# Transformer block pair: latent attention, SwiGLU, stick-breaking attention, mixture of experts

A Trainium2 kernel in raw Bass, and a series of changes to it. Each change is traced through the code, then its result is given.

The kernel streams every weight matrix except `router` through `raw`, a ring of 11 units of two halves each, loaded by the sync engine and counted on `landed`. The scalar engine copies each half, times a norm gain where `gain_of` gives one, into the six-slot ring `whi`; the vector engine writes the remainder into `wlo`. The tensor engine multiplies with both parts and counts consumed halves on `used`, so `hi_made`, `lo_made` and `used` order each slot from filling to reuse. The SwiGLU layers run group by group through `ffn`, and the expert layer repeats `ffn(2, i)` once per item, where an item is up to 128 gathered tokens of one expert. Activations move through PSUM banks, with semaphores for the hand-overs between engines.

## The inputs

The reference program's inputs, by name, type and shape:

~~~text
x: float32 [1, 256, 1024]
positions: int32 [1, 256]
attn_norm_0: float32 [1024]
mla_w_down_0: float32 [1024, 704]
mla_q_norm_0: float32 [384]
mla_w_uq_0: float32 [384, 1536]
mla_kv_norm_0: float32 [256]
mla_w_ukv_0: float32 [256, 2048]
mla_w_o_0: float32 [1024, 1024]
ffn_norm_0: float32 [1024]
ffn_w_gate_up_0: float32 [1024, 5632]
ffn_w_down_0: float32 [2816, 1024]
attn_norm_1: float32 [1024]
mla_w_down_1: float32 [1024, 704]
mla_q_norm_1: float32 [384]
mla_w_uq_1: float32 [384, 1536]
mla_kv_norm_1: float32 [256]
mla_w_ukv_1: float32 [256, 2048]
mla_w_o_1: float32 [1024, 1024]
ffn_norm_1: float32 [1024]
moe_router_1: float32 [1024, 8]
moe_w_gate_up_1: float32 [8, 1024, 5632]
moe_w_down_1: float32 [8, 2816, 1024]
kv_shared_norm: float32 [1024]
kv_shared_w: float32 [1024, 2048]
attn_norm_2: float32 [1024]
sb_w_q_2: float32 [1024, 1024]
sb_w_o_2: float32 [1024, 1024]
ffn_norm_2: float32 [1024]
ffn_w_gate_up_2: float32 [1024, 5632]
ffn_w_down_2: float32 [2816, 1024]
attn_norm_3: float32 [1024]
sb_w_q_3: float32 [1024, 1024]
sb_w_o_3: float32 [1024, 1024]
ffn_norm_3: float32 [1024]
moe_router_3: float32 [1024, 8]
moe_w_gate_up_3: float32 [8, 1024, 5632]
moe_w_down_3: float32 [8, 2816, 1024]
final_norm: float32 [1024]
~~~

## The kernel

This version passes the check below. Parts that the changes do not touch are left out, as marked.

~~~python
import numpy as np
from contextlib import ExitStack
import concourse.bass as bass
from concourse import mybir
F32 = mybir.dt.float32
F32R = mybir.dt.float32r
I32 = mybir.dt.int32
ALU = mybir.AluOpType
ACT = mybir.ActivationFunctionType
AX = mybir.AxisListType.X
P = 128
SEQ, D = 256, 1024
TC = SEQ // P
KD = D // P
HEADS = 8
Q_LORA, KV_LORA, ROPE = 384, 256, 64
DOWN = Q_LORA + KV_LORA + ROPE
QH = P + ROPE
CC = (Q_LORA + KV_LORA) // P
FF = 2816
N_EXP = 8
CHUNK = 64
EPS = 1e-6
MLA_SCALE = float(QH) ** -0.5
SB_SCALE = float(P) ** -0.5
NEG = -1e30
RAW = 11
RING = 6
HALF = 1024
GW = 256
NG = FF // GW
FU = 3 * NG
FH = 2 * FU
FC = FF // P
H_DOWN, H_UQ, H_UKV, H_WO = 0, 8, 14, 18
H_FFN = 26
GA = 6
H_FFN_B = H_FFN + 6 * GA
H_SBK = H_FFN + FH
H_SBQ, H_SBV, H_SBO = H_SBK + 8, H_SBK + 16, H_SBK + 24
H_MOE = H_SBK + 32
U_MOE = H_MOE // 2
AHEAD = (RING + 4 + 1) // 2
assert H_MOE % 2 == 0 and FU % RAW == 0 and FH % RING == 0
ITEMS = 12
G_ATTN0, G_Q, G_KV, G_FFN0, G_KVSH, G_ATTN1, G_FFN1, G_ALL = 0, 8, 11, 13, 21, 29, 37, 45
def half_width(h):
    return DOWN if h < H_UQ else 4 * QH if h < H_UKV else HALF
def gain_of(h):
    for first, last, g, chunks in ((H_DOWN, H_UQ, G_ATTN0, KD), (H_UQ, H_UKV, G_Q, 3), (H_UKV, H_WO, G_KV, 2),
                                   (H_SBK, H_SBQ, G_KVSH, KD), (H_SBQ, H_SBV, G_ATTN1, KD), (H_SBV, H_SBO, G_KVSH, KD)):
        if first <= h < last:
            return g + (h - first) % chunks
    return None
def build(nc, t, out):
    with ExitStack() as ctx:
        def sb(name, shape, dt=F32):
            return ctx.enter_context(nc.sbuf_tensor(name, shape, dt))
        def sem(name):
            return ctx.enter_context(nc.semaphore(name))
# ... lines 61 to 89 left out
        def over(*specs):
            with ExitStack() as e:
                return [e.enter_context(nc.sbuf_tensor(n, s, d)) for n, s, d in specs]
# ... lines 93 to 130 left out
        ps = ctx.enter_context(nc.psum_tensor("ps", [P, 8, 512], F32))
# ... lines 132 to 148 left out
        TRS = 4
# ... lines 150 to 178 left out
        def raw_half(hh):
            return raw[:, (hh // 2) % RAW, (hh % 2) * HALF:(hh % 2) * HALF + half_width(hh)]
        def w_hi(hh):
            return whi[:, hh % RING, :]
        def w_lo(hh):
            return wlo[:, hh % RING, :]
        def bank_gu(x, c, par):
            return par if x == 2 else 2 * par + c
        def bank_tr(x, par):
            return 2 + par if x == 2 else 4 + par
        def bank_out(x, c, n):
            return 4 + n if x == 2 else (6 + n if c == 0 else n)
        def parity(x, j):
            return (j + 1) % 2 if x == 1 else j % 2
        X_BANKS = [(0, 1, 2, 3), (4, 6, 5, 7), (0, 2, 1, 3), (0, 2, 1, 3)]
        def first_group(x):
            return 1 if x == 2 else 0
        FFN = [(GA, 2, H_FFN), (NG - GA, 2, H_FFN_B), (NG, 1, H_MOE)]
        @block.sync
        def _(sp_eng):
            def slot_free(u, i=0):
                if u >= RAW:
                    sp_eng.wait_ge(lo_made, i * FH + 2 * (u - RAW) + 2)
            def load(u, halves, i=0):
                slot_free(u, i)
                for dst, src in halves:
                    sp_eng.dma_start(dst, src).then_inc(landed[u % RAW], 16)
            def rows(u, w, r, width=HALF):
                return [(raw[:, u % RAW, n * HALF:n * HALF + width], w[r + n * P:r + (n + 1) * P, :]) for n in range(2)]
            def square(u0, w):
                for n in range(4):
                    load(u0 + n, rows(u0 + n, w, 256 * n))
            def swiglu_unit(u, x_unit, w_gu, w_dn, i=0):
                if x_unit < 2 * NG:
                    j, q = x_unit // 2, x_unit % 2
                    src = w_gu.rearrange("(k p) f -> p k f", p=P)[:, 4 * q:4 * q + 4, :]
                    dst = raw[:, u % RAW, :].rearrange("p (k f) -> p k f", k=4)
                    load(u, [(dst[:, :, g * GW:(g + 1) * GW], src[:, :, g * FF + j * GW:g * FF + (j + 1) * GW])
                             for g in range(2)], i)
                else:
                    load(u, rows(u, w_dn, (x_unit - 2 * NG) * 256), i)
            for n in range(2):
                w = slice(n * 512, (n + 1) * 512)
                sp_eng.dma_start(h[:, :, w], t["x"].rearrange("a (c p) d -> p (a c) d", p=P)[:, :, w]).then_inc(x_in[n], 16)
            gains = (("attn_norm_0", 8), ("mla_q_norm_0", 3), ("mla_kv_norm_0", 2), ("ffn_norm_0", 8),
                     ("kv_shared_norm", 8), ("attn_norm_1", 8), ("ffn_norm_1", 8))
            assert sum(n for _, n in gains) == G_ALL
            def gain_rows(names, row, ready):
                for name, n in names:
                    sp_eng.dma_start(grow[row:row + n, :], t[name].rearrange("(k c) -> k c", c=P)).then_inc(ready, 16)
                    row += n
            gain_rows(gains[:1], 0, gain0_in)
# ... lines 231 to 235 left out
            sp_eng.dma_start(posi[:, :], t["positions"].rearrange("a (c p) -> p (a c)", p=P),
                             allow_slow_non_contiguous=True).then_inc(pos_in, 16)
            sp_eng.dma_start(router[:, :, :], t["moe_router_1"].rearrange("(k p) e -> p k e", p=P)).then_inc(pos_in, 16)
            for hh0, w, ks, cols in ((H_UQ, t["mla_w_uq_0"], 3, 4 * QH), (H_UKV, t["mla_w_ukv_0"], 2, HALF)):
                for m in range(0, 2 * ks, 2):
# ... lines 241 to 243 left out
            square(H_WO // 2, t["mla_w_o_0"])
            order = list(range(2 * GA)) + [2 * NG + n for n in range(GA)] + \
                list(range(2 * GA, 2 * NG)) + [2 * NG + n for n in range(GA, NG)]
            for n, x_unit in enumerate(order):
                swiglu_unit(H_FFN // 2 + n, x_unit, t["ffn_w_gate_up_0"], t["ffn_w_down_0"])
            square(H_SBK // 2, t["kv_shared_w"][:, 0:D])
            square(H_SBQ // 2, t["sb_w_q_2"])
            square(H_SBV // 2, t["kv_shared_w"][:, D:2 * D])
            square(H_SBO // 2, t["sb_w_o_2"])
            def expert(e):
                return (t["moe_w_gate_up_1"][bass.ds(e, 1), :, :].rearrange("a k f -> (a k) f"),
                        t["moe_w_down_1"][bass.ds(e, 1), :, :].rearrange("a k f -> (a k) f"))
            def item_loads(i, now, following):
                for n in range(AHEAD, FU):
                    swiglu_unit(U_MOE + n, n, *now, i=i)
                for n in range(AHEAD):
                    swiglu_unit(U_MOE + FU + n, n, *following, i=i)
            first = (t["moe_w_gate_up_1"][0], t["moe_w_down_1"][0])
            for n in range(AHEAD):
                swiglu_unit(U_MOE + n, n, *first)
            with sp_eng.Fori(0, N_EXP - 1) as i:
                item_loads(i, expert(i), expert(i + 1))
            sp_eng.wait_ge(items_ready, 2)
            n_items = sp_eng.value_load(n_items_i[0:1, 0:1], min_val=N_EXP, max_val=ITEMS - 1)
            with sp_eng.Fori(N_EXP - 1, n_items) as i:
                e = sp_eng.value_load(item_expert[0:1, bass.ds(i, 1)], min_val=0, max_val=N_EXP - 1)
                e_next = sp_eng.value_load(item_expert[0:1, bass.ds(i + 1, 1)], min_val=0, max_val=N_EXP - 1)
                item_loads(i, expert(e), expert(e_next))
            for c in range(TC):
                sp_eng.wait_ge(y_ready[c], 1)
                sp_eng.dma_start(out[0, c * P:(c + 1) * P, :], yout[:, c, :]).then_inc(stored, 16)
            sp_eng.wait_ge(stored, 16 * TC)
        @block.gpsimd
        def _(pool):
            n = [0]
            def step(ins):
                n[0] += 1
                ins.then_inc(pool_step, 1)
                pool.wait_ge(pool_step, n[0])
            step(nc.gpsimd.memset(ident[:, :], 0.0))
            nc.gpsimd.affine_select(out=ident[:, :], in_=ident[:, :], compare_op=ALU.not_equal, fill=1.0,
                                    base=0, pattern=[[-1, P]], channel_multiplier=1).then_inc(ident_ready, 1)
            inv = 1.0 / (10000.0 ** (np.arange(0, ROPE, 2, dtype=np.float64) / ROPE))
            for c in range(ROPE // 2):
                nc.gpsimd.memset(invf[:, c:c + 1], float(np.float32(inv[c])))
            nc.gpsimd.memset(minus_half[:, :], -0.5)
            nc.gpsimd.memset(one[:, :], 1.0)
            nc.gpsimd.memset(ones[:, :], 1.0)
            nc.gpsimd.memset(neg_ones[:, :], -1.0)
            nc.gpsimd.memset(half_mask[0:1, 0:64], 1.0)
            nc.gpsimd.memset(half_mask[0:1, 64:128], 0.0)
            nc.gpsimd.memset(half_mask[0:1, 128:192], NEG)
            nc.gpsimd.memset(hide[:, :], 0.0)
            step(nc.gpsimd.memset(before[:, :], 0.0))
            nc.gpsimd.affine_select(out=before[:, :], in_=before[:, :], compare_op=ALU.is_ge, fill=1.0,
                                    base=0, pattern=[[-1, P]], channel_multiplier=1)
            nc.gpsimd.affine_select(out=hide[:, :], in_=hide[:, :], compare_op=ALU.is_gt, fill=NEG,
                                    base=0, pattern=[[1, P]], channel_multiplier=-1)
            nc.gpsimd.affine_select(out=neg_from[:, :], in_=neg_ones[:, :], compare_op=ALU.is_ge, fill=0.0,
                                    base=0, pattern=[[-1, P]], channel_multiplier=1)
            nc.gpsimd.iota(iota[:, :], [[1, P]], base=0, channel_multiplier=0,
                           allow_small_or_imprecise_dtypes=True).then_inc(consts, 1)
            def norm(k):
                pool.wait_ge(ss_ready[k], 2)
                step(nc.gpsimd.tensor_scalar(ms[:, k, :], ss[:, k, :], 1.0 / D, EPS, ALU.mult, ALU.add))
                nc.gpsimd.tensor_tensor(rstd[:, k, :], ms[:, k, :], minus_half[:, 0:TC], ALU.pow).then_inc(rstd_ready[k], 1)
            norm(0)
            pool.wait_ge(rstd_ready[0], 1)
            pool.wait_ge(c_ss, 4)
            for m, width in ((0, Q_LORA), (1, KV_LORA)):
                step(nc.gpsimd.tensor_tensor(cfac[:, m, :], css[:, m, :], rstd[:, 0, :], ALU.mult))
                step(nc.gpsimd.tensor_tensor(cfac[:, m, :], cfac[:, m, :], rstd[:, 0, :], ALU.mult))
                step(nc.gpsimd.tensor_scalar(cfac[:, m, :], cfac[:, m, :], 1.0 / width, EPS, ALU.mult, ALU.add))
                step(nc.gpsimd.tensor_tensor(cfac[:, m, :], cfac[:, m, :], minus_half[:, 0:TC], ALU.pow))
                step(nc.gpsimd.tensor_tensor(cfac[:, m, :], cfac[:, m, :], rstd[:, 0, :], ALU.mult))
            nc.gpsimd.tensor_scalar(qscale[:, 1, :], cfac[:, 0, :], -MLA_SCALE, None, ALU.mult)
            nc.gpsimd.tensor_scalar(qscale[:, 0, :], cfac[:, 0, :], MLA_SCALE, None, ALU.mult).then_inc(cfac_ready, 1)
            for k in range(1, 5):
                norm(k)
        @block.scalar
        def _(act):
            steps = [0]
            def step(ins):
                steps[0] += 1
                ins.then_inc(act_step, 1)
                act.wait_ge(act_step, steps[0])
            def copy(o, i, scale=1.0):
                return nc.scalar.activation(o, i, ACT.Copy, scale=scale)
            def split_high(hh, i=0):
                u = hh // 2
                act.wait_ge(landed[u % RAW], i * (32 * FU // RAW) + 32 * (u // RAW + 1))
                if hh >= RING:
                    act.wait_ge(used, i * FH + hh - RING + 1)
                g = gain_of(hh)
                copy(w_hi(hh)[:, 0:half_width(hh)], raw_half(hh),
                     scale=1.0 if g is None else gcol[:, g:g + 1]).then_inc(hi_made, 1)
            def split_high_unit(hh, i=0):
                if gain_of(hh) is not None:
                    split_high(hh)
                    split_high(hh + 1)
                    return
                u = hh // 2
                act.wait_ge(landed[u % RAW], i * (32 * FU // RAW) + 32 * (u // RAW + 1))
                act.wait_ge(used, i * FH + hh - RING + 2)
                copy(whi[:, hh % RING:hh % RING + 2, :].rearrange("p a w -> p (a w)"), raw[:, u % RAW, :]).then_inc(hi_made, 2)
            def squares(n, c, junk):
                nc.scalar.activation(junk, h[:, c, :], ACT.Square, accum_out=ss[:, n, c:c + 1]).then_inc(ss_ready[n], 1)
            def x_high(n, gain=None, banks=range(4)):
                for b in banks:
                    act.wait_ge(x_tr[n], b + 1)
                    if gain is None:
                        copy(xhi[:, 2 * b:2 * b + 2, :], ps[:, X_BANKS[n][b], :].rearrange("p (a s) -> p a s", a=2)
                             ).then_inc(xhi_ready[n], 2)
                        continue
                    for k in (2 * b, 2 * b + 1):
                        copy(xhi[:, k, :], ps[:, X_BANKS[n][b], (k % 2) * SEQ:(k % 2 + 1) * SEQ],
                             scale=gcol[:, gain + k:gain + k + 1]).then_inc(xhi_ready[n], 1)
            x_high(0, banks=[0])
            act.wait_ge(g_tr, 1)
            copy(gcol[:, 0:KD], ps[:, 7, 0:KD]).then_inc(g_ready, 1)
            x_high(0, banks=[1])
            act.wait_ge(g_ready, 1)
# ... lines 366 to 371 left out
            act.wait_ge(g_tr, 2)
            copy(gcol[:, KD:], ps[:, 0, KD:G_ALL]).then_inc(g_ready, 1)
            act.wait_ge(g_ready, 2)
            for hh in range(8, 11):
# ... lines 376 to 383 left out
            for c in range(TC):
                copy(cn[:, c, 0:Q_LORA], ps[:, 4 + 2 * c, 0:Q_LORA]).then_inc(cq_ready, 1)
            for b in range(3):
                act.wait_ge(c_tr, b + 1)
                n = min(2, CC - 2 * b)
                copy(chi[:, 2 * b:2 * b + n, :], ps[:, b, 0:n * SEQ].rearrange("p (a s) -> p a s", a=n)).then_inc(chi_ready, 1)
            act.wait_ge(cq_ready, 2)
            act.wait_ge(ckv_ready, 2)
# ... lines 392 to 395 left out
            def queries(b):
                copy(qT[:, 2 * b:2 * b + 2, :].rearrange("p a s -> p (a s)"), ps[:, b, :]).then_inc(qT_ready, 1)
            act.wait_ge(c_ss, 4)
            for b in range(2):
# ... lines 400 to 413 left out
            for b in range(2):
                act.wait_ge(rot_tr, b + 1)
                copy(qrT[:, 2 * b:2 * b + 2, :].rearrange("p a s -> p (a s)"), ps[:, 6 + b, :]).then_inc(qrT_ready, 1)
            def values(g):
                copy(v[:, 0, g * 512:(g + 1) * 512], ps[:, 4 + 2 * g, :], scale=cfac[:, 1, 0:1]).then_inc(v_ready[0], 1)
            act.wait_ge(cfac_ready, 1)
            act.wait_ge(used, H_UKV + 2)
# ... lines 421 to 425 left out
            def mla_exp(hd):
# ... lines 427 to 429 left out
                for c, (a, b) in enumerate(((0, 128), (128, 384))):
                    nc.scalar.activation(prob[:, hd % 2, a:b], ps[:, hd % 3, a:b], ACT.Exp, bias=nmx[:, hd, c:c + 1],
                                         scale=qscale[:, 0, c:c + 1], accum_out=rs[:, hd, c:c + 1]).then_inc(exp_done, 1)
            mla_exp(0)
            mla_exp(1)
            for hd in range(HEADS):
                act.wait_ge(pt_done, hd + 1)
                if hd >= 2:
                    act.wait_ge(o_done, hd - 1)
                copy(probT[:, hd % 2, :], ps[:, 3, 0:384]).then_inc(probT_ready, 1)
                act.wait_ge(o_done, hd + 1)
                copy(xhi[:, hd, :], ps[:, hd % 3, 0:SEQ]).then_inc(o_hi, 1)
                if hd + 2 < HEADS:
                    mla_exp(hd + 2)
# ... lines 444 to 446 left out
            def ffn(x, i=0):
                n, nt, base = FFN[x]
                def silu(j):
                    act.wait_ge(used, i * FH + base + 4 * (j + 1))
                    for c in range(nt):
                        if j >= 2 and c == 0:
                            act.wait_ge(gu_tr[x], i * n + j - 1)
                        nc.scalar.activation(gu[:, j % 2, c, :], ps[:, bank_gu(x, c, parity(x, j)), 0:GW], ACT.Silu,
                                             scale=1.0 if x == 2 else rstd[:, 1, c:c + 1]).then_inc(silu_done[x], 1)
                def high(j):
                    act.wait_ge(gu_tr[x], i * n + j + 1)
                    src = ps[:, bank_tr(x, j % 2), 0:2 * nt * P]
                    dst = ehi[:, 2 * j:2 * j + 2, :] if nt == 1 else hhi[:, 2 * j:2 * j + 2, :]
                    copy(dst.rearrange("p a s -> p (a s)"), src).then_inc(h_hi[x], 1)
                for j in range(first_group(x), n):
                    if j >= 1:
                        silu(j - 1)
                    if j >= 2:
                        high(j - 2)
                    for m in range(0, 4, 2):
                        split_high_unit(base + RING + 4 * j + m, i)
                silu(n - 1)
                high(n - 2)
                for f in range(2 * n):
                    if f == 2 * n - 1 and x == 2:
                        act.wait_ge(used, i * FH + H_MOE + FH)
                        for m in range(2):
                            copy(xhi[:, 4 * m:4 * m + 4, P:SEQ], ps[:, 4 + m, :].rearrange("p (a s) -> p a s", a=4)).then_inc(y_hi, 1)
                    if f % 2:
                        split_high_unit(base + RING + 4 * n + f - 1, i)
                    if f == 1:
                        high(n - 1)
                    if f == 17 and x == 2:
                        for b in range(2):
                            act.wait_ge(gathered, i * 2 + 2 + b + 1)
                            for k in range(4 * b, 4 * b + 4):
                                copy(xhi[:, k, 0:P], ps[:, 6 + b, (k % 4) * P:(k % 4 + 1) * P],
                                     scale=gcol[:, G_FFN1 + k:G_FFN1 + k + 1]).then_inc(xe_hi, 1)
            x_high(1, G_FFN0)
            squares(1, 0, xm[:, 0, :])
            act.wait_ge(rstd_ready[1], 1)
            ffn(0)
            ffn(1)
            def four(g):
                return sp[:, 4 * g:4 * g + 4, :], ps[:, 4 * g:4 * g + 4, 0:384]
            def softplus_part(g):
                step(nc.scalar.activation(four(g)[0], four(g)[0], ACT.Exp, scale=-1.0))
                nc.scalar.activation(four(g)[0], four(g)[0], ACT.Ln, bias=one[:, 0:1]).then_inc(ln_done, 1)
            def absolute(g):
                act.wait_ge(z_done, 4 * g + 4)
                step(nc.scalar.activation(four(g)[0], four(g)[1], ACT.Abs))
            def attend(g):
                for hd in range(4 * g, 4 * g + 4):
                    act.wait_ge(c_done, hd + 1)
                    nc.scalar.activation(sp[:, hd, :], ps[:, hd, 0:384], ACT.Exp).then_inc(a_ready, 1)
            def heads_high(g):
                for hd in range(4 * g, 4 * g + 4):
                    act.wait_ge(so_done, hd + 1)
                    copy(xhi[:, hd, :], ps[:, hd, 0:SEQ]).then_inc(so_hi, 1)
            x_high(2)
            squares(2, 0, sp[:, :, :].rearrange("p a s -> p (a s)")[:, 0:D])
            for m in range(8):
                if m == 6:
                    act.wait_ge(rb_mm, 2)
                    copy(rb[:, :], ps[:, 0, 0:SEQ]).then_inc(rb_ready, 1)
                split_high(H_SBK + RING + m)
            for m in range(8):
# ... lines 514 to 522 left out
            for n in range(2):
                copy(sv[:, 0, n * 512:(n + 1) * 512], ps[:, 4 + n, :], scale=rstd[:, 2, 0:1]).then_inc(sv_ready[0], 1)
            split_high(H_SBV + RING + 7)
            absolute(1)
# ... lines 527 to 534 left out
            for b in range(3):
                act.wait_ge(x_tr[3], b + 1)
                copy(xr[:, 2 * b:2 * b + 2, :], ps[:, X_BANKS[3][b], :].rearrange("p (a s) -> p a s", a=2)).then_inc(xhi_ready[3], 1)
            squares(3, 0, xm[:, 0, :])
            act.wait_ge(rstd_ready[3], 1)
            act.wait_ge(ss_ready[3], 2)
            copy(xm[:, 1, :], h[:, 1, :], scale=rstd[:, 3, 1:2]).then_inc(xm_ready, 1)
            act.wait_ge(gap_ready, 1)
            nc.scalar.activation(den[:, :], best[:, :], ACT.Exp).then_inc(gap_exp, 1)
            for b in range(2):
                act.wait_ge(gathered, b + 1)
                for k in range(4 * b, 4 * b + 4):
                    copy(xhi[:, k, 0:P], ps[:, 6 + b, (k % 4) * P:(k % 4 + 1) * P],
                         scale=gcol[:, G_FFN1 + k:G_FFN1 + k + 1]).then_inc(xe_hi, 1)
            for m in range(0, 4, 2):
                split_high_unit(H_MOE + RING + m)
            act.wait_ge(sel_tr, 1)
            copy(selT[:, :], ps[:, 6, 0:SEQ]).then_inc(selT_ready, 1)
            act.wait_ge(items_ready, 2)
            n_items = act.value_load(n_items_i[0:1, 0:1], min_val=N_EXP, max_val=ITEMS - 1)
            with act.Fori(0, n_items) as i:
                ffn(2, i)
                for m in range(0, 4, 2):
                    split_high_unit(H_MOE + RING + m, i + 1)
                act.wait_ge(sel_tr, i + 2)
                copy(selT[:, :], ps[:, 6, 0:SEQ]).then_inc(selT_ready, 1)
            act.wait_ge(gu_tr[2], n_items * NG)
            act.dma_start(gbc, t["final_norm"].partition_broadcast(P)).then_inc(gbc_in, 16)
            for c in range(TC):
                act.wait_ge(h_ready[4], n_items * 4 + 2 * c + 2)
                squares(4, c, yout[:, c, :])
            act.wait_ge(rstd_ready[4], 1)
            act.wait_ge(yg_ready, 1)
            copy(yout[:, 0, :], yg[:, 0, :], scale=rstd[:, 4, 0:1]).then_inc(y_ready[0], 1)
        @block.vector
        def _(dve):
            V = nc.vector
            steps = [0]
            def step(ins):
                steps[0] += 1
                ins.then_inc(dve_step, 1)
                dve.wait_ge(dve_step, steps[0])
            def split_low(hh, i=0):
                dve.wait_ge(hi_made, i * FH + hh + 1)
                w, g = half_width(hh), gain_of(hh)
                hi = w_hi(hh)[:, 0:w].bitcast(F32)
                if g is None:
                    V.tensor_tensor(w_lo(hh)[:, 0:w], raw_half(hh), hi, ALU.subtract).then_inc(lo_made, 1)
                else:
                    V.scalar_tensor_tensor(out=w_lo(hh)[:, 0:w], in0=raw_half(hh), scalar=gcol[:, g:g + 1], in1=hi,
                                           op0=ALU.mult, op1=ALU.subtract).then_inc(lo_made, 1)
            def split_low_unit(hh, i=0):
                if gain_of(hh) is not None:
                    split_low(hh)
                    split_low(hh + 1)
                    return
                dve.wait_ge(hi_made, i * FH + hh + 2)
                s = slice(hh % RING, hh % RING + 2)
                V.tensor_tensor(wlo[:, s, :].rearrange("p a w -> p (a w)"), raw[:, (hh // 2) % RAW, :],
                                whi[:, s, :].bitcast(F32).rearrange("p a w -> p (a w)"), ALU.subtract).then_inc(lo_made, 2)
            def squares(n, c, junk):
                V.tensor_tensor_reduce(out=junk, in0=h[:, c, :], in1=h[:, c, :], scale=1.0, scalar=0.0,
                                       op0=ALU.mult, op1=ALU.add, accum_out=ss[:, n, c:c + 1]).then_inc(ss_ready[n], 1)
            def row_factors(n, col):
                for c in range(TC):
                    V.tensor_scalar(diag[:, c, :] if n == 0 else sp[:, c, 0:P], ident[:, :], col(c), None, ALU.mult).then_inc(rb_diag, 1)
            def x_low(n, gain=None, banks=range(4)):
                for b in banks:
                    dve.wait_ge(xhi_ready[n], 2 * b + 2)
# ... lines 604 to 625 left out
            PI, MAGIC = 3.1415925, 12582912.0
# ... lines 627 to 712 left out
            def values(g):
                V.tensor_scalar(v[:, 1, g * 512:(g + 1) * 512], ps[:, 5 + 2 * g, :], cfac[:, 1, 1:2], None, ALU.mult).then_inc(v_ready[1], 1)
# ... lines 715 to 720 left out
            def mla_max(hd):
                dve.wait_ge(s_done, hd + 1)
                V.tensor_reduce(mx[:, hd, 0:1], ps[:, hd % 3, 0:128], AX, ALU.max)
                step(V.tensor_reduce(mx[:, hd, 1:2], ps[:, hd % 3, 128:384], AX, ALU.max))
                V.tensor_tensor(nmx[:, hd, :], mx[:, hd, :], qscale[:, 1, :], ALU.mult).then_inc(max_done, 1)
            def mla_low(hd):
                dve.wait_ge(o_hi, hd + 1)
                V.tensor_tensor(xlo[:, hd, :], ps[:, hd % 3, 0:SEQ], xhi[:, hd, :].bitcast(F32), ALU.subtract).then_inc(o_lo, 1)
            def normalise(hd):
                dve.wait_ge(exp_done, 2 * hd + 2)
                step(V.reciprocal(rr[:, hd, :], rs[:, hd, :]))
                for c, (a, b) in enumerate(((0, 128), (128, 384))):
                    V.tensor_scalar(prob[:, hd % 2, a:b], prob[:, hd % 2, a:b], rr[:, hd, c:c + 1], None, ALU.mult).then_inc(pn_ready, 1)
# ... lines 734 to 744 left out
            def residual(ready, bank):
                for n in range(2):
                    for c in range(TC):
                        hv = h[:, c, n * 512:(n + 1) * 512]
                        V.tensor_tensor(hv, ps[:, bank(c, n), :], hv, ALU.add).then_inc(ready, 1)
            dve.wait_ge(used, H_FFN)
            residual(h_ready[1], lambda c, n: 4 + 2 * c + n)
            def ffn(x, i=0):
                n, nt, base = FFN[x]
                def gate(j):
                    for c in range(nt):
                        dve.wait_ge(silu_done[x], (i * n + j) * nt + c + 1)
                        g = gu[:, j % 2, c, :]
                        up = ps[:, bank_gu(x, c, parity(x, j)), GW:2 * GW]
                        if x == 2:
                            V.tensor_tensor(g, up, g, ALU.mult).then_inc(gated[x], 1)
                        else:
                            V.scalar_tensor_tensor(out=g, in0=up, scalar=rstd[:, 1, c:c + 1], in1=g,
                                                   op0=ALU.mult, op1=ALU.mult).then_inc(gated[x], 1)
                def low(j):
                    dve.wait_ge(h_hi[x], i * n + j + 1)
                    src = ps[:, bank_tr(x, j % 2), 0:2 * nt * P]
                    hi = ehi[:, 2 * j:2 * j + 2, :] if nt == 1 else hhi[:, 2 * j:2 * j + 2, :]
                    lo = elo[:, 2 * j:2 * j + 2, :] if nt == 1 else hlo[:, 2 * j:2 * j + 2, :]
                    V.tensor_tensor(lo.rearrange("p a s -> p (a s)"), src, hi.bitcast(F32).rearrange("p a s -> p (a s)"),
                                    ALU.subtract).then_inc(h_lo[x], 1)
                for j in range(first_group(x), n):
                    if j >= 1:
                        gate(j - 1)
                    if j >= 2:
                        low(j - 2)
                    for m in range(0, 4, 2):
                        split_low_unit(base + RING + 4 * j + m, i)
                    if x == 2 and j == 4:
                        V.tensor_copy(gt[:, :], g_tab[:, bass.ds(i, 1), :].rearrange("p a c -> p (a c)")).then_inc(gt_ready, 1)
                        V.tensor_copy(pm[:, :, :], pm_tab[:, bass.ds(i + 1, 1), :, :].rearrange("p a b c -> p (a b) c")).then_inc(pm_ready, 1)
                        dve.wait_ge(pm_ready, i + 1)
                        dve.wait_ge(sel_tr, i + 1)
                        for c in range(TC):
                            V.tensor_scalar(sel[:, c, :], iota[:, :], pm[:, 0, c:c + 1], pm[:, 1, c:c + 1],
                                            ALU.is_equal, ALU.mult).then_inc(sel_ready, 1)
                gate(n - 1)
                low(n - 2)
                for f in range(2 * n):
                    if f == 2 * n - 1 and x == 2:
                        for m in range(2):
                            dve.wait_ge(y_hi, i * 2 + m + 1)
                            V.tensor_tensor(xlo[:, 4 * m:4 * m + 4, P:SEQ], ps[:, 4 + m, :].rearrange("p (a s) -> p a s", a=4),
                                            xhi[:, 4 * m:4 * m + 4, P:SEQ].bitcast(F32), ALU.subtract).then_inc(y_lo, 1)
                    if f % 2:
                        split_low_unit(base + RING + 4 * n + f - 1, i)
                    if f == 1:
                        low(n - 1)
                    if f == 17 and x == 2:
                        gathered_low(i + 1)
            def gathered_low(item):
                for b in range(2):
                    dve.wait_ge(xe_hi, item * KD + 4 * b + 4)
                    for k in range(4 * b, 4 * b + 4):
                        V.scalar_tensor_tensor(out=xlo[:, k, 0:P], in0=ps[:, 6 + b, (k % 4) * P:(k % 4 + 1) * P],
                                               scalar=gcol[:, G_FFN1 + k:G_FFN1 + k + 1], in1=xhi[:, k, 0:P].bitcast(F32),
                                               op0=ALU.mult, op1=ALU.subtract).then_inc(xe_lo, 1)
            x_low(1, G_FFN0)
            split_low(31)
            squares(1, 1, xm[:, 1, :])
            dve.wait_ge(rstd_ready[1], 1)
            for x in range(2):
                ffn(x)
                dve.wait_ge(used, FFN[x][2] + 6 * FFN[x][0])
                residual(h_ready[2], lambda c, n: bank_out(x, c, n))
            def evacuate(dst, bank0, ready, scale):
                for b in range(4):
                    V.scalar_tensor_tensor(out=dst[:, 2 * b:2 * b + 2, :], in0=ps[:, bank0 + b, :].rearrange("p (a s) -> p a s", a=2),
                                           scalar=scale, in1=rb[:, :].unsqueeze(1).to_broadcast([P, 2, SEQ]),
                                           op0=ALU.mult, op1=ALU.mult).then_inc(ready, 1)
            def softplus(g):
                dve.wait_ge(ln_done, g + 1)
                V.scalar_tensor_tensor(out=sp[:, 4 * g:4 * g + 4, :], in0=ps[:, 4 * g:4 * g + 4, 0:384], scalar=0.0,
                                       in1=sp[:, 4 * g:4 * g + 4, :], op0=ALU.max, op1=ALU.add).then_inc(sp_ready, 1)
            def heads_low(g):
                for hd in range(4 * g, 4 * g + 4):
                    dve.wait_ge(so_hi, hd + 1)
                    V.tensor_tensor(xlo[:, hd, :], ps[:, hd, 0:SEQ], xhi[:, hd, :].bitcast(F32), ALU.subtract).then_inc(so_lo, 1)
            x_low(2)
            squares(2, 1, sp[:, :, :].rearrange("p a s -> p (a s)")[:, D:2 * D])
            for m in range(8):
                if m == 1:
                    dve.wait_ge(rstd_ready[2], 1)
                    row_factors(1, lambda c: rstd[:, 2, c:c + 1])
                split_low(H_SBK + RING + m)
# ... lines 835 to 847 left out
            for n in range(2):
                V.tensor_scalar(sv[:, 1, n * 512:(n + 1) * 512], ps[:, 6 + n, :], rstd[:, 2, 1:2], None, ALU.mult).then_inc(sv_ready[1], 1)
            split_low(H_SBV + RING + 7)
            step(V.tensor_tensor(router[:, :, :], router[:, :, :],
# ... lines 852 to 866 left out
            dve.wait_ge(ss_ready[3], 2)
            V.tensor_scalar(xm[:, 0, :], h[:, 0, :], rstd[:, 3, 0:1], None, ALU.mult).then_inc(xm_ready, 1)
            dve.wait_ge(lg_done, 1)
            step(V.tensor_copy(lg[:, :, :].rearrange("p c e -> p (c e)"), ps[:, 5, 0:TC * N_EXP]))
            def per_token(a):
                return a.unsqueeze(2).to_broadcast([P, TC, N_EXP])
# ... lines 873 to 884 left out
            step(V.tensor_tensor(best[:, :], m2[:, :], m1[:, :], ALU.subtract))
            V.tensor_tensor(best[:, :], best[:, :], rstd[:, 3, :], ALU.mult).then_inc(gap_ready, 1)
            dve.wait_ge(pos_done, 1)
            step(V.tensor_copy(posn[:, :, :].rearrange("p c e -> p (c e)"), ps[:, 5, 16:32]))
# ... lines 889 to 901 left out
            step(V.tensor_reduce(tf[:, N_EXP:N_EXP + 3], prod[:, :, :], AX, ALU.add))
            V.tensor_copy(item_expert[:, :], tf[:, :]).then_inc(items_ready, 1)
            V.tensor_scalar(n_items_i[:, :], csum[:, N_EXP - 1:N_EXP], float(N_EXP), None, ALU.add).then_inc(items_ready, 1)
            gathered_low(0)
            split_low(H_SBO + RING + 7)
# ... lines 907 to 913 left out
            for c in range(TC):
                V.tensor_copy(pm_tab[:, 0:N_EXP, 0, c], posn[:, c, :])
                V.tensor_copy(pm_tab[:, 0:N_EXP, 1, c], msk[:, c, :])
                V.tensor_copy(g_tab[:, 0:N_EXP, c], gates[:, c, :])
            V.memset(pm_tab[:, N_EXP:ITEMS, :, :], 0.0).then_inc(h_ready[4], 4)
            step(V.memset(g_tab[:, N_EXP:ITEMS, :], 0.0))
            for c in range(TC):
                for src, dst in ((posn, pm_tab[:, N_EXP:N_EXP + 3, 0, c]), (msk, pm_tab[:, N_EXP:N_EXP + 3, 1, c]),
                                 (gates, g_tab[:, N_EXP:N_EXP + 3, c])):
                    step(V.tensor_tensor(prod[:, :, :], selr[:, :, :], src[:, c, :].unsqueeze(1).to_broadcast([P, 3, N_EXP]), ALU.mult))
                    step(V.tensor_reduce(dst, prod[:, :, :], AX, ALU.add))
                step(V.tensor_scalar(pm_tab[:, N_EXP:N_EXP + 3, 0, c], pm_tab[:, N_EXP:N_EXP + 3, 0, c], -float(P), None, ALU.add))
            for m in range(0, 4, 2):
                split_low_unit(H_MOE + RING + m)
            dve.wait_ge(items_ready, 2)
            n_items = dve.value_load(n_items_i[0:1, 0:1], min_val=N_EXP, max_val=ITEMS - 1)
            with dve.Fori(0, n_items) as i:
                ffn(2, i)
                for m in range(0, 4, 2):
                    split_low_unit(H_MOE + RING + m, i + 1)
                dve.wait_ge(gt_ready, i + 1)
                for c in range(TC):
                    for n in range(2):
                        dve.wait_ge(scattered, i * 4 + 2 * c + n + 1)
                        hv = h[:, c, n * 512:(n + 1) * 512]
                        V.scalar_tensor_tensor(out=hv, in0=ps[:, 2 + 2 * c + n, :], scalar=gt[:, c:c + 1], in1=hv,
                                               op0=ALU.mult, op1=ALU.add).then_inc(h_ready[4], 1)
            dve.wait_ge(gbc_in, 16)
            dve.wait_ge(h_ready[4], n_items * 4 + 4)
            for c in range(TC):
                V.tensor_tensor(yg[:, c, :], h[:, c, :], gbc, ALU.mult).then_inc(yg_ready, 1)
            dve.wait_ge(yg_ready, 2)
            dve.wait_ge(rstd_ready[4], 1)
            V.tensor_scalar(yout[:, 1, :], yg[:, 1, :], rstd[:, 4, 1:2], None, ALU.mult).then_inc(y_ready[1], 1)
        @block.tensor
        def _(pe):
            def mm3(o, a_hi, a_lo, b_hi, b_lo, start, stop):
                pe.matmul(o, a_hi, b_hi, start=start, stop=False, skip_group_check=True)
                pe.matmul(o, a_lo, b_hi, start=False, stop=False, skip_group_check=True)
                return pe.matmul(o, a_hi, b_lo, start=False, stop=stop, skip_group_check=True)
            def mm(o, a, b, start, stop):
                return pe.matmul(o, a, b, start=start, stop=stop, skip_group_check=True)
            def transpose_x(n, first, second):
                for b in range(4):
                    if b % 2 == 0:
                        pe.wait_ge(*(second if b else first))
                    for k in (2 * b, 2 * b + 1):
                        for c in range(TC):
# ... lines 962 to 1081 left out
            def outputs(hd):
                pe.wait_ge(probT_ready, hd + 1)
                o = ps[:, hd % 3, :]
                mm(o[:, 0:SEQ], v[:, 0, hd * P:(hd + 1) * P], probT[:, hd % 2, 0:SEQ], True, False)
                mm(o[:, P:SEQ], v[:, 1, hd * P:(hd + 1) * P], probT[:, hd % 2, SEQ:384], False, True).then_inc(o_done, 1)
# ... lines 1087 to 1129 left out
            def ffn(x, i=0):
                n, nt, base = FFN[x]
                def transposes(j):
                    pe.wait_ge(gated[x], (i * n + j + 1) * nt)
                    if j >= 2:
                        pe.wait_ge(h_lo[x], i * n + j - 1)
                    for b in range(2):
                        for c in range(nt):
                            o = (b * nt + c) * P
                            last = pe.transpose(ps[:, bank_tr(x, j % 2), o:o + P], gu[:, j % 2, c, b * P:(b + 1) * P], ident[:, :])
                    last.then_inc(gu_tr[x], 1)
                for j in range(first_group(x), n):
                    if x == 1 and j == 1:
                        pe.wait_ge(h_ready[2], 4)
                    products(x, j, i)
                    if j == 1 and x == 2:
                        pe.wait_ge(h_ready[4], i * 4 + 4)
                    if j >= 1:
                        transposes(j - 1)
                hi, lo = (ehi, elo) if nt == 1 else (hhi, hlo)
                for f in range(2 * n):
                    hh = base + 4 * n + f
                    pe.wait_ge(lo_made, i * FH + hh + 1)
                    if f % 2 == 0:
                        pe.wait_ge(h_lo[x], i * n + f // 2 + 1)
                    for c in range(nt):
                        for m in range(2):
                            w = slice(m * 512, (m + 1) * 512)
                            last = mm3(ps[:, bank_out(x, c, m), :], hi[:, f, c * P:(c + 1) * P], lo[:, f, c * P:(c + 1) * P],
                                       w_hi(hh)[:, w], w_lo(hh)[:, w], f == 0, f == 2 * n - 1)
                    last.then_inc(used, 1)
                    if f == 1:
                        transposes(n - 1)
                    if f == 11 and x == 2:
                        gather(i + 1)
            def gather(item):
                pe.wait_ge(sel_ready, item * 2 + 2)
                if not isinstance(item, int):
                    pe.wait_ge(selT_ready, item)
                for k in range(KD):
                    o = ps[:, 6 + k // 4, (k % 4) * P:(k % 4 + 1) * P]
                    for c in range(TC):
                        last = mm(o, xm[:, c, k * P:(k + 1) * P], sel[:, c, :], c == 0 and k % 4 == 0, c == TC - 1)
                    if k % 4 == 3:
                        last.then_inc(gathered, 1)
# ... lines 1175 to 1271 left out
INPUTS = ["x", "positions", "attn_norm_0", "mla_w_down_0", "mla_q_norm_0", "mla_w_uq_0", "mla_kv_norm_0",
# ... lines 1273 to 1275 left out
def kernel(**inputs):
# ... lines 1277 to 1280 left out
    for name in INPUTS:
        a = np.ascontiguousarray(inputs[name])
        arrays[f"{name}_dram"] = a
        t[name] = nc.dram_tensor(f"{name}_dram", a.shape, mybir.dt.from_np(a.dtype), kind="ExternalInput").ap()
    out = nc.dram_tensor("out_dram", (1, SEQ, D), F32, kind="ExternalOutput").ap()
# ... lines 1286 to 1289 left out
~~~

## The check

Each version is built for the chip and then run in the instruction-level simulator with its race detector on. The run must end, and the outputs must be finite and agree with the reference within bounds. A version can fail by a data race (a PSUM bank conflict among them), a semaphore race, a deadlock, NaN or inf, wrong values, a read of memory that it has not written, or a refusal by the build. The simulator fills memory that was never written with NaN and refuses most reads of bytes that still belong to an earlier tile.

## Change 1, to the kernel above

~~~diff
--- before.py
+++ after.py
@@ -584,10 +584,6 @@
                     V.scalar_tensor_tensor(out=w_lo(hh)[:, 0:w], in0=raw_half(hh), scalar=gcol[:, g:g + 1], in1=hi,
                                            op0=ALU.mult, op1=ALU.subtract).then_inc(lo_made, 1)
             def split_low_unit(hh, i=0):
-                if gain_of(hh) is not None:
-                    split_low(hh)
-                    split_low(hh + 1)
-                    return
                 dve.wait_ge(hi_made, i * FH + hh + 2)
                 s = slice(hh % RING, hh % RING + 2)
                 V.tensor_tensor(wlo[:, s, :].rearrange("p a w -> p (a w)"), raw[:, (hh // 2) % RAW, :],
~~~

The change removes from `split_low_unit` the branch that sent halves with a gain through two `split_low` calls, so every pair takes the single subtraction; `split_high_unit` keeps its branch. Two things are to be checked: whether `whi` plus `wlo` equals the gain-scaled weight for every half that `ffn` passes to `split_low_unit`, and whether `hi_made` covers both halves before the paired read.

`FFN[1]` is `(NG - GA, 2, H_FFN_B)`, so in `ffn(1)` n is 5 and base is 62. Its down-projection loop passes `base + RING + 4 * n + f - 1`, that is 88, 90, 92, 94 and 96. `gain_of` gives None for 88 to 91, but H_SBK is 92, and 92 to 97 get `G_KVSH` plus 0 to 5. For these six, `split_high` writes `whi` as raw times `gcol[:, g:g + 1]`. The one subtraction now left writes raw minus `whi` into `wlo`, so the two parts add up to the raw weight without its gain. `x_high(2)` passes no gain either, so six of the eight row chunks of the key weight lose `kv_shared_norm`, while halves 98 and 99, split by `split_low(H_SBK + RING + m)`, keep it.

Each `split_high` adds 1 to `hi_made`, and half 93 brings it to 94. `dve.wait_ge(hi_made, i * FH + hh + 2)` awaits 94 for hh 92, so both halves of `whi` are complete before the paired read. Ordering holds, and the values are wrong for any gain other than one.

Verdict: it gives wrong values.

Result: the version gave wrong values.

~~~text
output 0 (1, 256, 1024): relative error 5.744e-01 (under 2e-2 is asked for); farthest at (0, 79, 248): -8.133309364318848 for 13.29548168182373
~~~

## Change 2, to the kernel above

~~~diff
--- before.py
+++ after.py
@@ -338,10 +338,6 @@
                 copy(w_hi(hh)[:, 0:half_width(hh)], raw_half(hh),
                      scale=1.0 if g is None else gcol[:, g:g + 1]).then_inc(hi_made, 1)
             def split_high_unit(hh, i=0):
-                if gain_of(hh) is not None:
-                    split_high(hh)
-                    split_high(hh + 1)
-                    return
                 u = hh // 2
                 act.wait_ge(landed[u % RAW], i * (32 * FU // RAW) + 32 * (u // RAW + 1))
                 act.wait_ge(used, i * FH + hh - RING + 2)
@@ -584,10 +580,6 @@
                     V.scalar_tensor_tensor(out=w_lo(hh)[:, 0:w], in0=raw_half(hh), scalar=gcol[:, g:g + 1], in1=hi,
                                            op0=ALU.mult, op1=ALU.subtract).then_inc(lo_made, 1)
             def split_low_unit(hh, i=0):
-                if gain_of(hh) is not None:
-                    split_low(hh)
-                    split_low(hh + 1)
-                    return
                 dve.wait_ge(hi_made, i * FH + hh + 2)
                 s = slice(hh % RING, hh % RING + 2)
                 V.tensor_tensor(wlo[:, s, :].rearrange("p a w -> p (a w)"), raw[:, (hh // 2) % RAW, :],
~~~

The change removes the gain branch from both `split_high_unit` and `split_low_unit`, so every pair of halves is copied and subtracted without `gcol`. Two things are to be checked: whether the paired waits on `landed`, `used` and `hi_made` protect both ring slots of every pair, and whether each half for which `gain_of` returns an index still enters its product scaled by that gain.

`rows` gives each unit two transfers of 16, and the paired copy awaits `32 * (u // RAW + 1)` on `landed`, so both raw halves are in. For hh 92 it awaits `used` at 92 - 6 + 2 = 88. Slots 2 and 3 last held halves 86 and 87, and consuming half 87 brings `used` to 88. The copy adds 2 to `hi_made`, which reaches 94, the count `split_low_unit` awaits. Both ring slots of the pair are protected.

`ffn(1)`, with n 5 and base 62, passes in its down-projection loop pairs starting at 88, 90, 92, 94 and 96. `gain_of` returns 21 to 26 for halves 92 to 97, the first six chunks of `kv_shared_w[:, 0:D]`. `whi` is now the rounded raw weight and `wlo` its remainder, so their sum holds no `gcol` factor. The other operand does not supply it: `x_high(2)` and `x_low(2)` pass no gain. Halves 98 and 99 still go through `split_high(H_SBK + RING + m)` and are scaled. Six of eight chunks therefore enter the key product without `kv_shared_norm`, and the attention that follows works on wrong keys.

Verdict: it gives wrong values.

Result: the version gave wrong values.

~~~text
output 0 (1, 256, 1024): relative error 5.744e-01 (under 2e-2 is asked for); farthest at (0, 79, 248): -8.128880500793457 for 13.29548168182373
~~~

## Change 3, to the kernel above

~~~diff
--- before.py
+++ after.py
@@ -472,8 +472,7 @@
                         act.wait_ge(used, i * FH + H_MOE + FH)
                         for m in range(2):
                             copy(xhi[:, 4 * m:4 * m + 4, P:SEQ], ps[:, 4 + m, :].rearrange("p (a s) -> p a s", a=4)).then_inc(y_hi, 1)
-                    if f % 2:
-                        split_high_unit(base + RING + 4 * n + f - 1, i)
+                    split_high(base + RING + 4 * n + f, i)
                     if f == 1:
                         high(n - 1)
                     if f == 17 and x == 2:
@@ -546,8 +545,8 @@
                 for k in range(4 * b, 4 * b + 4):
                     copy(xhi[:, k, 0:P], ps[:, 6 + b, (k % 4) * P:(k % 4 + 1) * P],
                          scale=gcol[:, G_FFN1 + k:G_FFN1 + k + 1]).then_inc(xe_hi, 1)
-            for m in range(0, 4, 2):
-                split_high_unit(H_MOE + RING + m)
+            for m in range(4):
+                split_high(H_MOE + RING + m)
             act.wait_ge(sel_tr, 1)
             copy(selT[:, :], ps[:, 6, 0:SEQ]).then_inc(selT_ready, 1)
             act.wait_ge(items_ready, 2)
~~~

The change replaces `split_high_unit` with one `split_high` per half in the down-projection loop of the scalar engine's `ffn` and before its item loop. Two things are to be checked: whether each `split_high` waits on `landed` and `used` counts that cover its own `raw` half and `whi` slot, and whether `hi_made` reaches the count that each `split_low_unit` awaits without a circular wait.

Half hh lies in `raw` unit hh // 2, and `split_high` awaits `32 * (u // RAW + 1)` plus 96 per item on `landed`, the full count of the unit's two 16-increment transfers. Its slot hh % 6 last held half hh - 6, and it awaits `used` at hh - 5, which the consumption of that half supplies. The second half of a pair awaits the very count the paired copy awaited, hh - RING + 2 for the pair's first index; the first half awaits one less. Before the item loop, halves 130 to 133 await 125 to 128. Each slot and raw half is covered.

By odd `f` the scalar engine has split halves through `base + RING + 4 * n + f`, one `hi_made` each, which is the count that `split_low_unit` awaits there. No wait has grown. The first half of a pair moves to even `f`, where it needs only iteration `f` of the `tensor` loop, and that iteration reads a half six earlier. At `f == 1`, `high(n - 1)` still follows a wait for two down halves. Halves 92 to 97 keep their gain in both engines, and nothing circles.

Verdict: it passes the check.

Result: the version passed the check.
